# A change to a kernel

A Trainium2 kernel in raw Bass. Each change is traced through the code before it is run; then its result is given, and at the end why.

## The inputs

From the reference program:

~~~python
D_MODEL = 1024
BATCH = 1
SEQ = 1024
DEPTH = 1
DEC_BATCH = 8
DEC_SEQ = 8
PAST_LEN = 1024
PAGE_SIZE = 128
SB_HEADS = 8
SB_HEAD_DIM = 64
SB_WIDTH = SB_HEADS * SB_HEAD_DIM
SB_BLOCK = 128
SB_BIAS_INIT = -6.0
GLA_HEADS = 4
GLA_KEY_DIM = 64
GLA_VAL_DIM = 128
GLA_QK_WIDTH = GLA_HEADS * GLA_KEY_DIM
GLA_V_WIDTH = GLA_HEADS * GLA_VAL_DIM
GLA_GATE_RANK = 16
GLA_GATE_TEMP = 16.0
GLA_CHUNK = 16
MIX_WIDTH = SB_WIDTH + GLA_V_WIDTH
D_FF = 4 * D_MODEL
NORM_EPS = 1e-6
IN_SPLITS = (SB_WIDTH, SB_WIDTH, SB_WIDTH, GLA_QK_WIDTH, GLA_QK_WIDTH, GLA_V_WIDTH, GLA_V_WIDTH, GLA_GATE_RANK)
IN_WIDTH = 3 * SB_WIDTH + 2 * GLA_QK_WIDTH + 2 * GLA_V_WIDTH + GLA_GATE_RANK
kernel_name = "stickbreak_gla_hybrid_step"
_drawn_inputs = setup_inputs
def setup_inputs(seed: int = 0) -> dict:
    key = jax.random.key(seed)
    ks = jax.random.split(key, 24)
    n_pages = PAST_LEN // PAGE_SIZE
    n_used = DEC_BATCH * n_pages
    n_phys = n_used + max(1, n_used // 4)
    f32 = jnp.float32
    nrm = lambda k, s, sc: jax.random.normal(k, s, f32) * sc
    perm = jax.random.permutation(ks[7], n_phys)[:n_used].astype(jnp.int32)
    return {
        "x_prompt": nrm(ks[0], (BATCH, SEQ, D_MODEL), 1.0),
        "x_sample": nrm(ks[1], (DEC_BATCH, DEC_SEQ, D_MODEL), 1.0),
        "c_prompt": nrm(ks[2], (BATCH, D_MODEL), 1.0),
        "c_sample": nrm(ks[3], (DEC_BATCH, D_MODEL), 1.0),
        "cache_k": nrm(ks[4], (DEPTH, n_phys, PAGE_SIZE, SB_HEADS, SB_HEAD_DIM), 1.0),
        "cache_v": nrm(ks[5], (DEPTH, n_phys, PAGE_SIZE, SB_HEADS, SB_HEAD_DIM), 1.0),
        "state_gla": nrm(ks[6], (DEPTH, DEC_BATCH, GLA_HEADS, GLA_KEY_DIM, GLA_VAL_DIM), 0.3),
        "page_table": perm.reshape(DEC_BATCH, n_pages),
        "w_ada": nrm(ks[8], (DEPTH, D_MODEL, 6 * D_MODEL), 0.5 * D_MODEL ** -0.5),
        "b_ada": nrm(ks[9], (DEPTH, 6 * D_MODEL), 0.01),
        "g_mix": 1.0 + nrm(ks[10], (DEPTH, D_MODEL), 0.02),
        "w_in": nrm(ks[11], (DEPTH, D_MODEL, IN_WIDTH), D_MODEL ** -0.5),
        "b_sb": SB_BIAS_INIT + nrm(ks[20], (DEPTH, SB_HEADS), 0.5),
        "w_gla_gate": nrm(ks[12], (DEPTH, GLA_GATE_RANK, GLA_QK_WIDTH), GLA_GATE_RANK ** -0.5),
        "b_gla_gate": nrm(ks[13], (DEPTH, GLA_QK_WIDTH), 0.01),
        "g_gla_out": 1.0 + nrm(ks[14], (DEPTH, GLA_VAL_DIM), 0.02),
        "w_out": nrm(ks[15], (DEPTH, MIX_WIDTH, D_MODEL), MIX_WIDTH ** -0.5),
        "g_ffn": 1.0 + nrm(ks[16], (DEPTH, D_MODEL), 0.02),
        "w_up": nrm(ks[17], (DEPTH, D_MODEL, D_FF), D_MODEL ** -0.5),
        "w_down": nrm(ks[18], (DEPTH, D_FF, D_MODEL), D_FF ** -0.5),
        "g_final": 1.0 + nrm(ks[19], (D_MODEL,), 0.02),
    }
def setup_inputs(seed=0):
    import zlib
    import numpy as np
    out = dict(_drawn_inputs(seed))
    spreads = {}
    factors = {'cache_k': 3.261,
     'b_sb': 7.384,
     'b_gla_gate': 8.0,
     'g_gla_out': 26.539,
     'g_ffn': 6.151,
     'g_final': 7.956}
    for name, (base, spread) in spreads.items():
        noise = np.random.default_rng([zlib.crc32(name.encode()), seed]).standard_normal(out[name].shape)
        drawn = base * np.exp(spread * noise) if base else spread * noise
        out[name] = __import__('jax').numpy.asarray(drawn.astype(out[name].dtype))
    for name, factor in factors.items():
        out[name] = (out[name] * factor).astype(out[name].dtype)
    return out
~~~

## The kernel

This version passes the check below. Parts that the changes do not touch are left out, as marked.

~~~python
from contextlib import ExitStack, contextmanager
import concourse.bass as bass
from concourse import mybir
F32 = mybir.dt.float32
F32R = mybir.dt.float32r
BF16 = mybir.dt.bfloat16
ALU = mybir.AluOpType
ACT = mybir.ActivationFunctionType
P = 128
D = 1024
KD = D // P
TP = 1024
NSEQ, NEW = 8, 8
TS = NSEQ * NEW
# ... lines 15 to 18 left out
HEADS, HD = 8, 64
# ... lines 20 to 29 left out
NMOD = 1 + NSEQ
CHUNKS = [(0, 384), (384, 384), (768, 320)]
SUB = 32
QUAD = 32
ROW_Q, ROW_K, ROW_V = 0, SB, 2 * SB
ROW_QG = 3 * SB
ROW_KG = ROW_QG + GH * GK
ROW_VG = ROW_KG + GH * GK
ROW_RG = ROW_VG + GH * GV
ROW_A = ROW_RG + GH * GV
LAST = IN_W - P
VEC_B = 2 * KD + 3
SH1, SC1, GA1, SH2, SC2, GA2 = range(6)
class Program:
    def __init__(self, nc, io, ctx):
        self.nc, self.io, self.ctx = nc, io, ctx
        self.psum = ctx.enter_context(nc.psum_tensor("psum", [P, 8, 512], F32))
        self.bank = [self.psum[:, i, :] for i in range(8)]
        self.ident = self.sb("ident", [P, P])
        self.ident16 = self.sb("ident16", [P, P], BF16)
# ... lines 50 to 66 left out
        before = self.nc.snapshot_sems()
# ... lines 68 to 79 left out
class Panels:
    def __init__(self, g, ctx, tag, buffers=None):
        self.raw = buffers.raw if buffers else [g.sb(f"{tag}_raw{i}", [P, KD, PANEL], ctx=ctx) for i in range(2)]
# ... lines 83 to 87 left out
    def load(self, dma, src, cols, s):
        dma.dma_start(self.raw[s][:], src[:, cols].rearrange("(k p) c -> p k c", p=P)).then_inc(self.loaded[s], 16)
    def first_hi(self, act):
        act.wait_ge(self.loaded[0], 16)
        act.copy(self.hi[0][:], self.raw[0][:]).then_inc(self.hi_done, 1)
    def first_lo(self, pool):
        pool.wait_ge(self.hi_done, 1)
        pool.tensor_tensor(self.lo[0][:], self.raw[0][:], self.hi[0][:], ALU.subtract).then_inc(self.lo_done, 1)
def condition(pe, g, bank, w, k0, n, cols=slice(0, 512)):
    for k in range(k0, k0 + n):
        q = k % 4 * QUAD
        last = pe.matmul(bank[q:q + QUAD, cols], g.cT[:, k, :], w[:, k - k0, :], start=(k < 4), stop=(k >= 4),
                         skip_group_check=True)
# ... lines 101 to 103 left out
        last = pe.matmul(bank[:, c0 + m * NMOD:c0 + (m + 1) * NMOD], rows[:, m * P:(m + 1) * P], g.gather[:],
                         start=True, stop=True, skip_group_check=True)
    return last
def add_bias(dve, g, bank, c0, tile, n):
    bias = g.vecT[:, VEC_B + tile:VEC_B + tile + n].rearrange("p (m o) -> p m o", o=1).to_broadcast([P, n, NMOD])
# ... lines 109 to 114 left out
def stage_start(g, w_in):
# ... lines 116 to 121 left out
    with ExitStack() as ctx:
# ... lines 123 to 159 left out
        with nc.Block() as block:
# ... lines 161 to 179 left out
            def _(pool):
# ... lines 181 to 188 left out
                pool.tensor_copy(g.ident16[:], g.ident[:]).then_inc(s_const, 1)
# ... lines 190 to 197 left out
            def _(act):
# ... lines 199 to 204 left out
                act.activation(spare[:], cx[:], ACT.Exp, scale=-1.0).then_inc(s_e, 1)
                act.wait_ge(s_eps, 1)
                for i in range(9):
# ... lines 208 to 211 left out
                    act.activation(ss[0:n, i:i + 1], ss[0:n, i:i + 1], ACT.Ln, scale=1.0 / D, bias=g.eps[0:n, :]).then_inc(s_ln, 1)
                    act.wait_ge(s_ln, i + 1)
                    act.activation(ss[0:n, i:i + 1], ss[0:n, i:i + 1], ACT.Exp, scale=-0.5).then_inc(s_rstd, 1)
                w_in.first_hi(act)
                act.wait_ge(s_mod, 2)
                for j, (gi, t0, n, k) in enumerate(steps[:NPR]):
# ... lines 218 to 220 left out
                    for out, done in ((hT_hi[:, k, t0 * P:t0 * P + 512], s_hi), (tmp[j % 3], s_tmp)):
                        act.activation(out, g.bank[j % NB][:], ACT.Identity, scale=g.mul1[:, k, 0:1], bias=g.mod(SH1, k)).then_inc(done, 1)
            @block.vector
            def _(dve):
# ... lines 225 to 228 left out
                dve.tensor_scalar(spare[:], spare[:], 1.0, None, ALU.add).then_inc(s_silu, 1)
# ... lines 230 to 251 left out
                for j, (gi, t0, n, k) in enumerate(steps):
# ... lines 253 to 258 left out
                    else:
# ... lines 260 to 267 left out
                        dve.tensor_tensor(by_seq(t[:, 0:TS]), by_seq(t[:, 0:TS]), seq_row(g.modT[:, SH1 * KD + k, 1:NMOD]),
                                          ALU.add).then_inc(s_dtmp, 1)
# ... lines 270 to 316 left out
def stage_project_in(g, w, hT_hi, hT_lo):
    nc, io = g.nc, g.io
    w_in = io["w_in"][0]
# ... lines 320 to 333 left out
    with ExitStack() as ctx:
# ... lines 335 to 347 left out
        with nc.Block() as block:
            @block.sync
            def _(sp):
# ... lines 351 to 359 left out
                for p in range(NP):
                    if p + 2 < NP:
                        row, n = PANELS[p + 2]
                        sp.wait_ge(w.lo_done, p + 1)
                        sp.dma_start(w.raw[p % 2][:, :, 0:n], w_in[:, row:row + n].rearrange("(k p) c -> p k c", p=P)).then_inc(w.loaded[p % 2], 16)
# ... lines 365 to 387 left out
            def _(pool):
                for p in range(1, NP):
                    n = PANELS[p][1]
                    pool.wait_ge(w.hi_done, p + 1)
                    pool.tensor_tensor(w.lo[p % 2][:, :, 0:n], w.raw[p % 2][:, :, 0:n], w.hi[p % 2][:, :, 0:n],
# ... lines 393 to 428 left out
            def evacuate(eng, copy, mine):
# ... lines 430 to 438 left out
                def group(j):
# ... lines 440 to 449 left out
                    else:
                        n = P if m < NT else TS
                        v, half = divmod(p - V0, 2)
                        copy(vst[v][0:n, m, half * PANEL:(half + 1) * PANEL], g.bank[j % NB][0:n, 0:PANEL]).then_inc(s_ev[mine], 1)
# ... lines 454 to 467 left out
            def _(act):
                def round_hi(p):
# ... lines 470 to 473 left out
                    act.copy(w.hi[p % 2][:, :, 0:n], w.raw[p % 2][:, :, 0:n]).then_inc(w.hi_done, 1)
# ... lines 475 to 480 left out
class PairOperands:
    LO, HI = slice(0, HD), slice(HD, P)
    def __init__(self, g, ctx):
        sb = lambda *a: g.sb(*a, ctx=ctx)
        self.g = g
        self.ones = sb("pa_ones", [P, 512], F32R)
# ... lines 487 to 498 left out
        self.s_c = g.sem("pa_constants")
    def streamed(self, ctx):
# ... lines 501 to 504 left out
        self.later = [sb(f"pa_later{i}", [P, 512], F32R) for i in range(2)]
        self.v = sb("pa_v", [P, NT, SB])
        self.bias = sb("pa_bias_rows", [P, HEADS, P], F32R)
# ... lines 508 to 512 left out
    def load_values(self, sp):
        v = self.g.io["v_prompt"].rearrange("l b (n p) h d -> p (l b n) (h d)", p=P)
        for half in (slice(4, NT), slice(0, 4)):
            sp.dma_start(self.v[:, half, :], v[:, half, :]).then_inc(self.s_v, 16)
    def scale(self, pool, p, slot):
        pool.wait_ge(self.loaded[slot], 32 * (p // 2 + 1))
        pool.tensor_scalar(self.q[slot][:], self.q[slot][:], HD ** -0.5, 0.0, ALU.mult, ALU.add).then_inc(self.scaled, 1)
# ... lines 520 to 535 left out
    def bias_rows(self, dve):
# ... lines 537 to 542 left out
        for r, src in ((0, self.b_hi[:].bitcast(F32)), (32, self.b[:]), (64, self.b_hi[:].bitcast(F32)), (96, self.b[:])):
            row = src[r:r + 1].rearrange("p (h o) -> p h o", o=1).to_broadcast([1, HEADS, P])
            dve.tensor_copy(self.bias[r:r + 1], row).then_inc(self.s_bd, 1)
def stage_project_gla_and_sample_attention(g, prompt):
    nc, io = g.nc, g.io
    w_in = io["w_in"][0]
    TILES = [ROW_QG + i * P for i in range((ROW_VG - ROW_QG) // P)] + [ROW_RG + i * P for i in range((ROW_A - ROW_RG) // P)]
    assert len(TILES) == NSEQ
    NCOL = HEADS * NEW
    with ExitStack() as ctx:
        sb = lambda *a: g.sb(*a, ctx=ctx)
        kpg = [sb(f"sa_k{i}", [P, NPAGE, SB]) for i in range(2)]
        vpg = [sb(f"sa_v{i}", [P, NPAGE, SB]) for i in range(2)]
        kT = sb("sa_kT", [P, 2, 4, P])
        raw = [sb(f"pg_raw{i}", [P, KD, P]) for i in range(2)]
        whi = [sb(f"pg_hi{i}", [P, KD, P], F32R) for i in range(2)]
        wlo = [sb(f"pg_lo{i}", [P, KD, P], F32R) for i in range(2)]
        stg = [sb(f"pg_stage{i}", [P, T]) for i in range(2)]
        vnew = sb("sa_vnew", [TS, SB])
        qnew, knew = (kT[:].rearrange("k j p c -> k (j p c)")[:, i * 4 * TS:(i + 1) * 4 * TS].rearrange("k (p t) -> k p t", p=4)
                             for i in range(2))
        qbd = sb("sa_qbd", [P, NSEQ, 4, QUAD])
        table = ctx.enter_context(nc.sbuf_tensor("sa_table", [1, NSEQ * NPAGE], mybir.dt.int32))
        bsb = sb("sa_bsb", [33, HEADS])
        bst = sb("sa_bias_rows", [33, HEADS // 2, QUAD], F32R)
        ones = prompt.ones[0:33]
        onecol = sb("sa_one_column", [TS, 1])
        negtri = sb("sa_negtri", [TS, TS])
        orows = sb("sa_out_rows", [P, 2, P])
        orow = [orows[:, i, :] for i in range(2)]
        mask16 = orows[0:TS].rearrange("k a b -> k (a b)").bitcast(BF16).rearrange("k (s h q) -> k s h q", s=NSEQ, h=HEADS)
        spn = sb("sa_spn", [TS, NSEQ, 4, QUAD])
        newsum = sb("sa_new_sums", [P, NSEQ])
        wn = sb("sa_wn", [TS, NSEQ, 4, QUAD])
        a = sb("sa_a", [P, NPAGE * P])
        later = sb("sa_later", [P, NPAGE * P])
        w = sb("sa_w", [P, NPAGE, P])
        brow = w[0:33].rearrange("o j r -> o (j r)")[:, 0:512].rearrange("o (j h q) -> o j h q", j=NPAGE, h=HEADS).bitcast(F32R)
        o = g.sample_o
        s_in = g.sem("sa_inputs_loaded")
        s_tab = g.sem("sa_table_loaded")
        s_k = [g.sem(f"sa_k{i}_loaded") for i in range(2)]
        s_v = [g.sem(f"sa_v{i}_loaded") for i in range(2)]
        s_raw = [g.sem(f"pg_raw{i}_loaded") for i in range(2)]
# ... lines 587 to 591 left out
        s_c = g.sem("sa_constants")
        s_cd = g.sem("sa_dve_constants")
        s_kt = g.sem("sa_k_transposed")
        s_kta = g.sem("sa_kT_act_copied")
        s_ktd = g.sem("sa_kT_dve_copied")
        s_qk = g.sem("sa_scored")
        s_zn = g.sem("sa_new_scored")
        s_act = g.sem("sa_act_chain")
        s_sp = g.sem("sa_softplus")
        s_sum = g.sem("sa_later_keys_summed")
        s_x = g.sem("sa_sums_subtracted")
        s_wn = g.sem("sa_new_weights")
        s_ns = g.sem("sa_new_sums_done")
# ... lines 605 to 610 left out
        s_wz = g.sem("sa_weights_zeroed")
        s_oe = g.sem("sa_out_evacuated")
        s_ot = g.sem("sa_out_turned")
        O, ZN = g.bank[6], g.bank[7]
        Z = g.psum[:, 4:6, :].rearrange("r b k -> r (b k)")
# ... lines 616 to 619 left out
            for j in range(NPAGE):
                page = eng.value_load(table[0:1, bass.ds(s * NPAGE + j, 1)], min_val=0, max_val=pool_rows.shape[0] - 1)
                eng.dma_start(pages[:, j, :], pool_rows[bass.ds(page, 1)].rearrange("o p d -> (o p) d")).then_inc(sem, 16)
        with nc.Block() as block:
# ... lines 624 to 629 stand in the diff
                sp.dma_start(bsb[:], io["b_sb"].to_broadcast([33, HEADS])).then_inc(s_in, 16)
                sp.wait_ge(s_tab, 16)
                def k_pages(s, slot):
                    at_least(sp, s_kt, (s - 2) * NPAGE + NPAGE)
                    load_pages(sp, io["cache_k"], kpg[slot], s, s_k[slot])
                def weights(i):
                    at_least(sp, s_lo, i - 1)
                    sp.dma_start(raw[i % 2][:], w_in[:, TILES[i]:TILES[i] + P].rearrange("(k p) c -> p k c", p=P)).then_inc(s_raw[i % 2], 16)
# ... lines 638 to 644 stand in the diff
                    if s + 1 < NSEQ:
                        k_pages(s + 1, (s + 1) % 2)
                    if s > 0:
                        store(s - 1)
                    if s + 2 < NSEQ:
                        weights(s + 2)
# ... lines 651 to 655 left out
            def _(pool):
                pool.memset(qbd[:], 0.0).then_inc(s_c, 1)
                pool.memset(spn[:], 0.0).then_inc(s_c, 1)
                pool.memset(prompt.ones[:].bitcast(F32), 1.0).then_inc(s_c, 1)
                pool.memset(w[0:33], 0.0).then_inc(s_c, 1)
                pool.memset(onecol[:], 1.0).then_inc(s_c, 1)
                pool.memset(negtri[:], -1.0).then_inc(s_c, 1)
                pool.memset(mask16, 0.0).then_inc(s_c, 1)
                pool.wait_ge(s_c, 7)
                pool.affine_select(out=negtri[:], in_=negtri[:], compare_op=ALU.is_ge, fill=0.0, base=0,
                                   pattern=[[-1, TS]], channel_multiplier=1).then_inc(s_c, 1)
                pool.affine_select(out=mask16, in_=mask16, compare_op=ALU.is_ge, fill=NEG, base=0,
                                   pattern=[[-NEW, NSEQ], [0, HEADS], [0, NEW]], channel_multiplier=1).then_inc(s_c, 1)
                pool.memset(wn[:], 0.0).then_inc(s_wz, 1)
                pool.memset(bst[:].bitcast(F32), 0.0).then_inc(s_wz, 1)
                pool.wait_ge(s_c, 9)
                pool.affine_select(out=mask16, in_=mask16, compare_op=ALU.is_gt, fill=NEG, base=0,
# ... lines 673 to 677 left out
                def low(i):
                    pool.wait_ge(s_hi, i + 1)
                    pool.tensor_tensor(wlo[i % 2][:], raw[i % 2][:], whi[i % 2][:], ALU.subtract).then_inc(s_lo, 1)
# ... lines 681 to 683 left out
                for s in range(1, NSEQ):
                    low(s)
                    v_pages(s)
# ... lines 687 to 718 stand in the diff
                                at_least(pe, s_wd if j % 2 else s_wa, s)
                            for p in range(4):
                                last = pe.transpose(TB[j % 2][:, p * P:(p + 1) * P], kpg[slot][:, j, p * P:(p + 1) * P], g.ident[:])
                            last.then_inc(s_kt, 1)
                            pieces(between, 1)
                        if j > 0:
                            i = j - 1
                            pe.wait_ge(s_ktd if i % 2 else s_kta, s * 4 + i // 2 + 1)
                            for p in range(4):
                                last = pe.matmul(Z[p * QUAD:(p + 1) * QUAD, i * P:(i + 1) * P], qbd[:, s, p, :], kT[:, i % 2, p, :],
                                                 start=False, stop=True, skip_group_check=True)
# ... lines 730 to 736 left out
                def turn_out(s, slot):
                    pe.wait_ge(s_oe, s + 1)
                    at_least(pe, s_o, 2 * s)
                    pe.transpose(O[:, (2 + slot) * P:(3 + slot) * P], orow[slot], g.ident[:]).then_inc(s_ot, 1)
                def values(s, slot, between):
                    pe.wait_ge(s_wa, s + 1)
                    pe.wait_ge(s_wd, s + 1)
                    pe.wait_ge(s_wn, 1)
                    pe.wait_ge(s_ns, 1)
                    at_least(pe, s_oe, s - 1)
                    out = O[:, slot * P:(slot + 1) * P]
                    new = wn[:].rearrange("k s p c -> k (s p c)")
                    for p in range(4):
                        q = slice(p * QUAD, (p + 1) * QUAD)
                        pe.matmul(out[q], new[:, bass.ds(s * P + p * QUAD, QUAD)], vnew[:, p * P:(p + 1) * P],
                                  start=True, stop=False, skip_group_check=True)
                    pe.wait_ge(s_v[slot], s // 2 * 128 + 128)
                    for j in range(NPAGE):
                        for p in range(4):
                            q = slice(p * QUAD, (p + 1) * QUAD)
                            last = pe.matmul(out[q], w[:, j, q], vpg[slot][:, j, p * P:(p + 1) * P],
                                             start=False, stop=(j == NPAGE - 1), skip_group_check=True)
                        if j == NPAGE - 1:
                            last.then_inc(s_pv, 1)
                        pieces(between, 2)
                def pieces(of, count):
                    for _ in range(count):
                        next(of, None)
                def dense(i, chunks):
                    for c in chunks:
                        t0, tw = CHUNKS[c]
# ... lines 768 to 773 stand in the diff
                            if k == KD - 1:
                                last.then_inc(s_mm, 1)
                            yield
                for s in range(NSEQ):
                    if s > 0:
                        turn_weights(s - 1)
                    first = dense(s, [0])
# ... lines 781 to 786 stand in the diff
                        values(s - 1, (s - 1) % 2, chunks)
                    pieces(chunks, 2 * KD + 1)
                turn_weights(NSEQ - 1)
# ... lines 790 to 793 left out
            def _(act):
                def chain(z, out, i):
                    act.activation(out, z, ACT.Abs).then_inc(s_act, 1)
                    act.wait_ge(s_act, i * 3 + 1)
                    act.activation(out, out, ACT.Exp, scale=-1.0).then_inc(s_act, 1)
                    act.wait_ge(s_act, i * 3 + 2)
# ... lines 800 to 811 stand in the diff
                    act.copy(w[:, 0:4, :].rearrange("k j r -> k (j r)"), TB[0]).then_inc(s_wa, 1)
                def stay(s, slot):
                    if s > 0:
                        turned_weights(s - 1)
                    for j in range(0, NPAGE, 2):
# ... lines 817 to 824 stand in the diff
                    act.wait_ge(s_x, s + 1)
                    act.activation(a[:], a[:], ACT.Exp).then_inc(s_w, 1)
                def high(i):
                    act.wait_ge(s_raw[i % 2], i // 2 * 16 + 16)
                    at_least(act, s_mm, 3 * (i - 2) + 3)
                    act.copy(whi[i % 2][:], raw[i % 2][:]).then_inc(s_hi, 1)
                for s in range(NSEQ):
# ... lines 832 to 837 stand in the diff
            def _(dve):
                dve.wait_ge(s_in, 64)
                dve.wait_ge(s_c, 7)
                b = bsb[:].rearrange("o (j h q) -> o j h q", j=1, q=1).to_broadcast([33, NPAGE, HEADS, NEW])
                for row in (slice(0, 1), slice(32, 33)):
                    dve.tensor_copy(brow[row], b[row]).then_inc(s_cd, 1)
                dve.wait_ge(s_cd, 2)
                dve.tensor_tensor(brow[32:33], b[32:33], brow[32:33], ALU.subtract).then_inc(s_cd, 1)
                dve.wait_ge(s_wz, 2)
                dve.wait_ge(s_cd, 3)
                for row in (slice(0, 1), slice(32, 33)):
                    dve.tensor_copy(bst[row, :, 0:16], brow[row, 0].rearrange("o (p h) q -> o p (h q)", h=2)).then_inc(s_cd, 1)
                for h in range(2):
                    rows = slice(h * HD, (h + 1) * HD)
# ... lines 852 to 863 stand in the diff
                    for j in range(1, NPAGE, 2):
                        dve.wait_ge(s_kt, s * NPAGE + j + 1)
                        at_least(dve, s_qk, s * NPAGE + j - 1)
                        dve.tensor_copy(kT[:, j % 2].rearrange("k p c -> k (p c)"), TB[1][:]).then_inc(s_ktd, 1)
# ... lines 868 to 870 left out
                    dve.tensor_copy(w[:, 4:8, :].rearrange("k j r -> k (j r)"), TB[1]).then_inc(s_wd, 1)
                def sums(s):
                    dve.wait_ge(s_act, (s + 1) * 3 + 3)
# ... lines 874 to 879 stand in the diff
                    dve.tensor_tensor(a[:], Z, later[:], ALU.subtract).then_inc(s_x, 1)
                def evacuate(i, chunks):
                    for c in chunks:
# ... lines 883 to 886 left out
                def out_rows(s, slot):
                    dve.wait_ge(s_pv, s + 1)
                    dve.tensor_copy(orow[slot], O[:, slot * P:(slot + 1) * P]).then_inc(s_oe, 1)
                def turned(s, slot):
                    dve.wait_ge(s_ot, s + 1)
                    for h in range(2):
                        part = slice(h * HD, (h + 1) * HD)
                        src = O[part, (2 + slot) * P:(3 + slot) * P].rearrange("d (p c) -> d p c", p=4)[:, :, h * NEW:(h + 1) * NEW]
                        to = o[part].rearrange("d p s q -> d p (s q)")[:, :, bass.ds(s * NEW, NEW)]
# ... lines 896 to 901 stand in the diff
                    if s > 0:
                        out_rows(s - 1, (s - 1) % 2)
                    if s > 1:
# ... lines 905 to 909 left out
def stage_prompt_attention(g, ops):
# ... lines 911 to 937 left out
    with ExitStack() as ctx:
# ... lines 939 to 943 left out
        later = ops.later
# ... lines 945 to 948 left out
        s_sp = g.sem("pa_softplus")
# ... lines 950 to 960 left out
        C, O = g.bank[6], g.bank[7]
        Z = g.psum
        def z(u, h):
            n = 2 * (u % NZ)
            return Z[:, n + h.start:n + h.stop, 0:width(u)]
        def ring(t, depth, u, h):
            return t[:, u % depth, h, 0:width(u)]
        with g.nc.Block() as block:
# ... lines 969 to 977 left out
            def _(pool):
                pool.memset(ops.bias[:].bitcast(F32), 0.0).then_inc(ops.s_bz, 1)
# ... lines 980 to 982 left out
            def _(pe):
                def score(u):
# ... lines 985 to 994 left out
                    for h in range(2):
                        done = pe.matmul(g.bank[2 * (u % NZ) + h][:, 0:n], ops.bias[HALF[h], 2 * p + h, :], ops.ones[HALF[h], 0:n],
# ... lines 997 to 999 left out
                    if diagonal:
                        for h in range(2):
                            pe.matmul(g.bank[2 * (u % NZ) + h][:, 0:P], g.ident16[:], g.causal16[:], start=False,
                                      stop=True).then_inc(s_z, 1)
                def subtract_later(u):
                    p, c, j = block_of(u)
                    n = width(u)
                    for h in range(2):
                        out = g.bank[2 * (u % NZ) + h]
                        pe.wait_ge(s_sl, 2 * u + h + 1)
                        pe.matmul(out[:, 0:n], ops.tri[:], sh[:, u % NS, h, 0:n], start=False, stop=False, skip_group_check=True)
                        done = pe.matmul(out[:, 0:n], ops.tri[:], sl[:, u % NS, h, 0:n], start=False, stop=first(u),
                                         skip_group_check=True)
                        if not first(u):
                            x = left(c, j + 1)
                            pe.wait_ge(s_e, carries_before(u))
                            done = pe.matmul(out[:, x - left(c, j):n], ops.spread[:, h, :], later[(carries_before(u) - 1) % 2][:, x:512],
                                             start=False, stop=True, skip_group_check=True)
                        done.then_inc(s_y, 1)
                def carry(u):
# ... lines 1020 to 1024 left out
                    for h in range(2):
                        pe.matmul(C[:, x:512], ops.pick[:, h, :], sh[:, u % NS, h, 0:n], start=(first(u) and h == 0), stop=False,
                                  skip_group_check=True)
                        done = pe.matmul(C[:, x:512], ops.pick[:, h, :], sl[:, u % NS, h, 0:n], start=False, stop=True,
                                         skip_group_check=True)
                    done.then_inc(s_cs, 1)
                def multiply(u):
# ... lines 1032 to 1038 left out
                    for h in range(2):
                        head = (2 * p + h) * HD
                        done = pe.matmul(O[HALF[h], x:512], ops.v[:, j, head:head + HD], w[:, u % NW, h, 0:n], start=first(u),
                                         stop=last(u), skip_group_check=True)
# ... lines 1043 to 1054 left out
            def _(act):
                def chain(u):
                    for h in halves(u):
                        n = 2 * u + h.stop
                        at_least(act, s_sl, n - 2 * NA)
                        act.wait_ge(s_z, n)
                        act.activation(ring(a_, NA, u, h), z(u, h), ACT.Abs).then_inc(s_abs, h.stop - h.start)
                    for h in halves(u):
                        act.wait_ge(s_abs, 2 * u + h.stop)
                        act.activation(ring(a_, NA, u, h), ring(a_, NA, u, h), ACT.Exp, scale=-1.0).then_inc(s_exp, h.stop - h.start)
                    for h in halves(u):
                        act.wait_ge(s_exp, 2 * u + h.stop)
                        act.activation(ring(a_, NA, u, h), ring(a_, NA, u, h), ACT.Ln, bias=1.0).then_inc(s_ln, h.stop - h.start)
                def weights(u):
                    at_least(act, s_pv, multiplied(u - NW))
                    for h in halves(u):
                        act.wait_ge(s_y, 2 * u + h.stop)
                        act.activation(ring(w, NW, u, h), z(u, h), ACT.Exp).then_inc(s_w, h.stop - h.start)
                def carry_hi(u):
# ... lines 1074 to 1077 left out
                    act.copy(later[m % 2][:, x:512], C[:, x:512]).then_inc(s_eh, 1)
                for s in range(TOTAL + 2):
                    if s >= 2:
                        weights(s - 2)
                        carry_hi(s - 2)
                    if s < TOTAL:
                        chain(s)
            @block.vector
            def _(dve):
                def softplus(u, h):
# ... lines 1088 to 1091 left out
                    dve.scalar_tensor_tensor(out=a, in0=z(u, h), scalar=0.0, in1=a, op0=ALU.max, op1=ALU.add).then_inc(s_sp, inc)
                    dve.wait_ge(s_sp, n)
# ... lines 1094 to 1099 left out
                def carry_lo(u):
# ... lines 1101 to 1105 left out
                    dve.tensor_tensor(later[m % 2][rows, x:512], C[rows, x:512], later[m % 2][rows, x:512],
                                      ALU.subtract).then_inc(s_e, 1)
                def output(u):
# ... lines 1109 to 1111 left out
                    dve.tensor_copy(g.op_hi[:, p, cols], O).then_inc(s_oh, 1)
                    dve.wait_ge(s_oh, 2 * p + 2 - c)
                    dve.tensor_tensor(g.op_lo[:, p, cols], O, g.op_hi[:, p, cols], ALU.subtract).then_inc(s_ol, 1)
# ... lines 1115 to 1130 left out
def stage_gla(g):
# ... lines 1132 to 1136 left out
    with ExitStack() as ctx:
# ... lines 1138 to 1194 left out
        s_c = g.sem("gl_constants")
# ... lines 1196 to 1239 left out
        with nc.Block() as block:
            @block.sync
            def _(sp):
# ... lines 1243 to 1256 left out
                def weights(i):
                    at_least(sp, s_am, BEFORE[i] + 1)
                    chunk, m = divmod(i, 4)
                    half, k = divmod(m, 2)
                    c0 = 2 * D + chunk * 512 + half * 256
                    part = io["w_ada"][0][k * 4 * P:(k + 1) * 4 * P, c0:c0 + 256]
                    sp.dma_start(wa[SLOT[i]], part.rearrange("(k p) c -> p k c", p=P)).then_inc(s_wa[SLOT[i]], 16)
# ... lines 1264 to 1327 left out
            def _(act):
                act.wait_ge(s_nb, 1)
                n = 0
                for m in range(2):
                    for c, (t0, tw) in enumerate(CHUNKS):
                        act.wait_ge(s_gate, 3 * m + c + 1)
                        act.activation(nx[:, m, t0:t0 + tw], g.bank[3 * m + c][:, 0:tw], ACT.Identity, scale=-1.0,
                                       bias=negb[:, m:m + 1]).then_inc(s_a, 1)
# ... lines 1336 to 1338 left out
                act.activation(bc[:], bc[:], ACT.Exp, scale=-1.0).then_inc(s_a, 1)
                act.wait_ge(s_a, 8)
                act.activation(bc[:], bc[:], ACT.Ln, bias=1.0).then_inc(s_a, 1)
# ... lines 1342 to 1347 left out
                act.activation(dec[:, :, NT:], bc[:, :, TP + NEW - 1:T:NEW], ACT.Exp, scale=-GATE).then_inc(s_a, 1)
                act.wait_ge(s_d, 5)
                act.activation(kend[:], kend[:], ACT.Exp, scale=GATE).then_inc(s_a, 1)
                act.wait_ge(s_d, 7)
                act.activation(nx[:, :, 0:TP], nx[:, :, 0:TP], ACT.Exp, scale=-GATE).then_inc(s_a, 1)
                act.activation(kinv[:], bc[:, :, TP:T], ACT.Exp, scale=GATE).then_inc(s_a, 1)
                act.activation(nx[:, :, TP:T], bc[:, :, TP:T], ACT.Exp, scale=-GATE).then_inc(s_a, 1)
                def key_exps(i):
                    if i >= 2:
                        act.wait_ge(s_qd, 3 * (i - 1))
                    act.activation(eb[i % 2][:], bc[:, :, tile(i)], ACT.Exp, scale=-GATE).then_inc(s_eb, 1)
                    for m in range(2):
                        act.wait_ge(s_D, 2 * i + m + 1)
                        act.activation(ki[i % 2][:, m], ki[i % 2][:, m], ACT.Exp, scale=GATE).then_inc(s_E, 1)
# ... lines 1362 to 1366 left out
                def norms(i):
# ... lines 1368 to 1373 left out
                    act.activation(rs[0:rows, i], rs[0:rows, i], ACT.Ln, scale=1.0 / GV, bias=g.eps[0:rows, :]).then_inc(s_rl, 1)
                    act.wait_ge(s_rl, i + 1)
                    act.activation(rs[0:rows, i], rs[0:rows, i], ACT.Exp, scale=-0.5).then_inc(s_rs, 1)
                def gate_ln(i):
# ... lines 1378 to 1383 left out
                    act.activation(x, x, ACT.Exp, scale=-1.0).then_inc(s_se, 1)
                    act.wait_ge(s_se, 4 * i + 2)
                    act.activation(x, x, ACT.Ln, bias=1.0).then_inc(s_se, 1)
                def gate_exp(i):
                    x = sr[i % 2][:, :, 0:size(i)]
                    act.wait_ge(s_sd, i + 1)
                    act.activation(x, x, ACT.Exp).then_inc(s_se, 1)
# ... lines 1391 to 1413 left out
            def _(dve):
# ... lines 1415 to 1515 left out
                def state(i):
                    dve.wait_ge(s_ds, i + 1)
                    at_least(dve, s_st, 4 * i)
                    for h in range(GH):
                        r = HALF[h % 2]
                        dve.scalar_tensor_tensor(out=st[r, h, :], in0=st[r, h, :], scalar=dec[r, h // 2, i:i + 1],
                                                 in1=DS[r, h * GV:(h + 1) * GV], op0=ALU.mult, op1=ALU.add).then_inc(s_st, 1)
# ... lines 1523 to 1527 left out
                def sample_states(pair):
                    dve.wait_ge(s_xp, pair + 1)
                    for s in (2 * pair, 2 * pair + 1):
                        for h in range(GH):
                            r = HALF[h % 2]
                            c0 = (s % 2 * 2 + h // 2) * GV
                            dve.scalar_tensor_tensor(out=s0[r, s, h, :], in0=s0[r, s, h, :], scalar=dec[r, h // 2, NT + s:NT + s + 1],
                                                     in1=XP[r, c0:c0 + GV], op0=ALU.mult, op1=ALU.add).then_inc(s_x, 1)
# ... lines 1536 to 1680 left out
class SecondNorm:
# ... lines 1682 to 1698 left out
    def rstd(self, act, c, bank):
        t0, tw = CHUNKS[c]
        act.activation(self.rb[:, t0:t0 + tw], bank[:, 0:tw], ACT.Ln, scale=1.0 / D, bias=self.g.eps[:]).then_inc(self.s_ln, 1)
        act.wait_ge(self.s_ln, c + 1)
        act.activation(self.rb[:, t0:t0 + tw], self.rb[:, t0:t0 + tw], ACT.Exp, scale=-0.5).then_inc(self.s_rb, 1)
# ... lines 1704 to 1717 left out
    def high(self, act, j):
# ... lines 1719 to 1721 left out
        if j % 2:
            act.activation(g.op_hi[:, k, cols], self.xn[j % 4][:, 0:w], ACT.Identity, bias=g.mod(SH2, k)).then_inc(self.s_hi, 1)
# ... lines 1724 to 1760 left out
def stage_project_out_and_norm(g, w, w_mlp, n2):
# ... lines 1762 to 1768 left out
    with ExitStack() as ctx:
# ... lines 1770 to 1772 left out
        ones = g.sb("out_ones", [P, P], ctx=ctx)
# ... lines 1774 to 1776 left out
        s_c = g.sem("out_ones_set")
# ... lines 1778 to 2165 left out
def build(nc, io):
    with ExitStack() as ctx:
# ... lines 2168 to 2170 left out
        with ExitStack() as c:
            ops = PairOperands(g, c)
            with g.part():
                with ExitStack() as early:
                    w_in = Panels(g, early, "in")
# ... lines 2176 to 2197 left out
def kernel(**inputs):
# ... lines 2199 to 2203 left out
    for name in INS:
        a = np.ascontiguousarray(inputs[name])
        arrays[f"in_{name}"] = a
        io[name] = nc.dram_tensor(f"in_{name}", a.shape, mybir.dt.from_np(a.dtype), kind="ExternalInput").ap()
    for name, shape in OUTS:
        io[name] = nc.dram_tensor(name, shape, F32, kind="ExternalOutput").ap()
# ... lines 2210 to 2212 left out
~~~

## The check

Each version is built for the chip and then run in the instruction-level simulator with its race detector on. The run must end, and the outputs must be finite and agree with the reference within bounds. A version can fail by a data race, a semaphore race, a deadlock, NaN or inf, wrong values, a read of memory that it has not written, or a refusal by the build. The simulator fills memory that was never written with NaN and refuses most reads of bytes that still belong to an earlier tile. The race detector takes semaphore waits and drains, with what follows from them, as order. Queue order serves between TensorE's matmuls and transposes, except in the row-tile case below; on another engine it does not order a compute instruction's write after an earlier compute instruction's read, whatever the distance. It also counts as data races, when nothing orders them, two engines on one PSUM bank and 32-partition quadrant, reads included; two matmuls from different row tiles of one tiling mode into one bank and quadrant; and two Pool instructions in which different Q7 cores both read or both write the same 16 partitions, the cores being counted from each operand's start partition. A wait on an engine's compute instruction covers its earlier compute instructions. Most reads of SBUF or PSUM bytes last written under another tensor's name are refused, padding included.

## Change 1, to the kernel above

~~~diff
--- before.py
+++ after.py
@@ -624,6 +624,7 @@
             @block.sync
             def _(sp):
                 sp.dma_start(table[:], io["page_table"].rearrange("s (o n) -> o (s n)", o=1)).then_inc(s_tab, 16)
+                sp.dma_start(raw[0][:], w_in[:, TILES[0]:TILES[0] + P].rearrange("(k p) c -> p k c", p=P)).then_inc(s_raw[0], 16)
                 sp.dma_start(vnew[:], io["v_sample"].rearrange("l s t h d -> (l s t) (h d)")).then_inc(s_in, 16)
                 for t, row in ((qnew, ROW_Q), (knew, ROW_K)):
                     sp.dma_start(t, g.projT[row:row + SB, TP:T].rearrange("(m p) t -> p m t", p=P)).then_inc(s_in, 16)
@@ -638,7 +639,6 @@
                 def store(i):
                     sp.wait_ge(s_ev, 3 * i + 3)
                     sp.dma_start(g.projT[TILES[i]:TILES[i] + P, :], stg[i % 2][:]).then_inc(s_st[i % 2], 16)
-                weights(0)
                 k_pages(0, 0)
                 weights(1)
                 for s in range(NSEQ):
@@ -687,32 +687,40 @@
                 prompt.constants(pool)
             @block.tensor
             def _(pe):
-                pe.wait_ge(s_in, 64)
-                pe.wait_ge(s_c, 10)
-                pe.wait_ge(s_cd, 7)
-                bias = brow.rearrange("o j h q -> o (j h q)")
-                pe.matmul(ZN[0:TS, :], ones[:, 0:TS].bitcast(F32), bias.bitcast(F32), start=True, stop=False, skip_group_check=True)
-                zn = ZN[0:TS, :].rearrange("k (s p c) -> k p s c", s=NSEQ, p=4)
-                for p in range(4):
-                    pe.matmul(zn[:, p], knew[:, p, :], qbd[:, :, p, 0:16],
-                              start=False, stop=False, skip_group_check=True)
-                pe.matmul(ZN[0:TS, :], g.ident16[0:TS, 0:TS], mask16.rearrange("p s h q -> p (s h q)"),
-                          start=False, stop=True, skip_group_check=True).then_inc(s_zn, 1)
-                pe.wait_ge(s_sp, 1)
-                pe.matmul(ZN[0:TS, :], negtri[:], spn[:, :, :, 0:16].rearrange("k s p c -> k (s p) c"),
-                          start=False, stop=True, skip_group_check=True).then_inc(s_zn, 1)
-                for s in range(NSEQ):
-                    last = pe.matmul(O[:, s:s + 1], spn[:, s].rearrange("k p c -> k (p c)"), onecol[:], start=True, stop=True,
-                                     skip_group_check=True)
-                last.then_inc(s_zn, 1)
+                def new_scores():
+                    pe.wait_ge(s_in, 64)
+                    pe.wait_ge(s_c, 10)
+                    bias = brow.rearrange("o j h q -> o (j h q)")
+                    pe.matmul(ZN[0:TS, :], ones[:, 0:TS].bitcast(F32), bias.bitcast(F32), start=True, stop=False, skip_group_check=True)
+                    zn = ZN[0:TS, :].rearrange("k (s p c) -> k p s c", s=NSEQ, p=4)
+                    for p in range(4):
+                        pe.matmul(zn[:, p], knew[:, p, :], qbd[:, :, p, 0:16],
+                                  start=False, stop=False, skip_group_check=True)
+                    pe.matmul(ZN[0:TS, :], g.ident16[0:TS, 0:TS], mask16.rearrange("p s h q -> p (s h q)"),
+                              start=False, stop=True, skip_group_check=True).then_inc(s_zn, 1)
+                def new_sums():
+                    pe.wait_ge(s_sp, 1)
+                    pe.matmul(ZN[0:TS, :], negtri[:], spn[:, :, :, 0:16].rearrange("k s p c -> k (s p) c"),
+                              start=False, stop=True, skip_group_check=True).then_inc(s_zn, 1)
+                    for s in range(NSEQ):
+                        last = pe.matmul(O[:, s:s + 1], spn[:, s].rearrange("k p c -> k (p c)"), onecol[:], start=True, stop=True,
+                                         skip_group_check=True)
+                    last.then_inc(s_zn, 1)
                 def score(s, between):
                     slot = s % 2
                     at_least(pe, s_x, s)
                     pe.wait_ge(s_k[slot], s // 2 * 128 + 128)
-                    for half in range(2):
-                        pe.matmul(Z[:, half * 512:half * 512 + 512], bst[:].rearrange("o p c -> o (p c)"), ones, start=True, stop=False,
-                                  skip_group_check=True)
+                    def bias_scores():
+                        for half in range(2):
+                            pe.matmul(Z[:, half * 512:half * 512 + 512], bst[:].rearrange("o p c -> o (p c)"), ones, start=True, stop=False,
+                                      skip_group_check=True)
                     for j in range(NPAGE + 1):
+                        if j == 1 and s == 0:
+                            pe.wait_ge(s_cd, 7)
+                            bias_scores()
+                            new_scores()
+                        elif j == 0 and s > 0:
+                            bias_scores()
                         if j < NPAGE:
                             at_least(pe, s_ktd if j % 2 else s_kta, s * 4 + j // 2)
                             if j < 2:
@@ -768,6 +776,8 @@
                         if c == 0:
                             pe.wait_ge(s_lo, i + 1)
                         at_least(pe, s_ev, 3 * i + c - 2)
+                        if i == 0 and c == 2:
+                            pe.wait_ge(s_wn, 1)
                         for k in range(KD):
                             last = three_products(pe, DB[c][:, 0:tw], whi[i % 2][:, k, :], wlo[i % 2][:, k, :],
                                                   g.op_hi[:, k, t0:t0 + tw], g.op_lo[:, k, t0:t0 + tw], k, KD)
@@ -781,6 +791,9 @@
                     score(s, first)
                     pieces(first, KD + 1)
                     chunks = dense(s, [1, 2])
+                    if s == 0:
+                        pieces(chunks, KD)
+                        new_sums()
                     if s > 1:
                         turn_out(s - 2, s % 2)
                     if s > 0:
@@ -800,12 +813,11 @@
                     act.activation(out, out, ACT.Ln, bias=1.0).then_inc(s_act, 1)
                 act.wait_ge(s_raw[0], 16)
                 act.copy(whi[0][:], raw[0][:]).then_inc(s_hi, 1)
-                act.wait_ge(s_zn, 1)
-                chain(ZN[0:TS, :], a[0:TS, 0:512], 0)
-                act.wait_ge(s_zn, 2)
-                act.wait_ge(s_wz, 1)
-                act.activation(wn[:, :, :, 0:16].rearrange("k s p c -> k (s p) c"), ZN[0:TS, :].rearrange("k (x c) -> k x c", c=16),
-                               ACT.Exp).then_inc(s_wn, 1)
+                def new_weights():
+                    act.wait_ge(s_zn, 2)
+                    act.wait_ge(s_wz, 1)
+                    act.activation(wn[:, :, :, 0:16].rearrange("k s p c -> k (s p) c"), ZN[0:TS, :].rearrange("k (x c) -> k x c", c=16),
+                                   ACT.Exp).then_inc(s_wn, 1)
                 def turned_weights(s):
                     act.wait_ge(s_wt, 2 * s + 1)
                     at_least(act, s_pv, s)
@@ -817,8 +829,12 @@
                         act.wait_ge(s_kt, s * NPAGE + j + 1)
                         at_least(act, s_qk, s * NPAGE + j - 1)
                         act.copy(kT[:, j % 2].rearrange("k p c -> k (p c)"), TB[0][:]).then_inc(s_kta, 1)
+                    if s == 0:
+                        act.wait_ge(s_zn, 1)
+                        chain(ZN[0:TS, :], later[0:TS, 0:512], 0)
                     act.wait_ge(s_qk, s * NPAGE + NPAGE)
-                    act.wait_ge(s_sp, s + 1)
+                    if s > 0:
+                        act.wait_ge(s_sp, s + 1)
                     at_least(act, s_wt, 2 * s)
                     chain(Z, a[:], s + 1)
                 def weights(s, slot):
@@ -832,6 +848,8 @@
                     stay(s, s % 2)
                     if s + 1 < NSEQ:
                         high(s + 1)
+                    if s == 0:
+                        new_weights()
                     weights(s, s % 2)
                 turned_weights(NSEQ - 1)
             @block.vector
@@ -852,12 +870,11 @@
                     src = qnew[rows].rearrange("k p (s q) -> k p s q", s=NSEQ)
                     dve.tensor_scalar(qbd[rows, :, :, h * NEW:(h + 1) * NEW].rearrange("k s p q -> k p s q"), src, HD ** -0.5, None,
                                       ALU.mult).then_inc(s_cd, 1)
-                dve.wait_ge(s_act, 3)
-                x = lambda t: t.rearrange("k (x c) -> k x c", c=16)
-                dve.scalar_tensor_tensor(out=spn[:, :, :, 0:16].rearrange("k s p c -> k (s p) c"), in0=x(ZN[0:TS, :]), scalar=0.0,
-                                         in1=x(a[0:TS, 0:512]), op0=ALU.max, op1=ALU.add).then_inc(s_sp, 1)
-                dve.wait_ge(s_zn, 3)
-                dve.tensor_copy(newsum[:], O[:, 0:NSEQ]).then_inc(s_ns, 1)
+                def new_softplus():
+                    dve.wait_ge(s_act, 3)
+                    x = lambda t: t.rearrange("k (x c) -> k x c", c=16)
+                    dve.scalar_tensor_tensor(out=spn[:, :, :, 0:16].rearrange("k s p c -> k (s p) c"), in0=x(ZN[0:TS, :]), scalar=0.0,
+                                             in1=x(later[0:TS, 0:512]), op0=ALU.max, op1=ALU.add).then_inc(s_sp, 1)
                 def keys(s):
                     if s > 0:
                         turned_weights(s - 1)
@@ -874,6 +891,8 @@
                     dve.scalar_tensor_tensor(out=a[:], in0=Z, scalar=0.0, in1=a[:], op0=ALU.max, op1=ALU.add).then_inc(s_sp, 1)
                     dve.wait_ge(s_sp, s + 2)
                     if s == 0:
+                        dve.wait_ge(s_zn, 3)
+                        dve.tensor_copy(newsum[:], O[:, 0:NSEQ]).then_inc(s_ns, 1)
                         dve.wait_ge(s_ns, 1)
                     dve.tensor_tensor_scan(later[:, ::-1], a[:, ::-1], a[:, ::-1], newsum[:, s:s + 1], ALU.add, ALU.max).then_inc(s_sum, 1)
                     dve.wait_ge(s_sum, s + 1)
@@ -896,6 +915,8 @@
                         dve.tensor_copy(to, src).then_inc(s_o, 1)
                 for s in range(NSEQ):
                     keys(s)
+                    if s == 0:
+                        new_softplus()
                     evacuate(s, [0])
                     sums(s)
                     evacuate(s, [1, 2])
~~~

### Trace

1. The diff, hunk by hunk.
   - SP: the load of `raw[0]` moves to just after the table load. It touches `raw[0]` and `s_raw[0]`.
   - SP: `weights(0)` goes.
   - PE: the new-key block becomes `new_scores` and `new_sums` (ZN bank 7, O bank 6, `s_zn`). `bias_scores` moves inside the page loop, to j = 1 for s = 0.
   - PE: `dense` waits `s_wn` before chunk 2 of i = 0.
   - PE: `pieces(chunks, KD)` and `new_sums()` are added at s = 0.
   - ACT: the new-key chain leaves the head of the queue, and `new_weights` becomes a function.
   - ACT: at s = 0, `chain(ZN..., later[0:TS, 0:512], 0)` follows the `kT` copies, and the `s_sp` wait applies only for s > 0.
   - ACT: `new_weights()` follows `high(1)`.
   - DVE: `new_softplus` becomes a function and reads `later` instead of `a`.
   - DVE: the copy to `newsum` moves into `sums(0)`.
   - DVE: `new_softplus()` runs after `keys(0)`.

2. SP. The moved load is the same as `weights(0)`, whose guard `at_least(sp, s_lo, i - 1)` asks for −1. It increments `s_raw[0]` by 16, and only one load of slot 0 precedes `weights(2)`. ACT waits 16. This closes.

3. Deadlock around `s_zn`, `s_sp`, `s_wn`.
   - PE at s = 0: transposes j = 0 give `s_kt` 1. At j = 1 it waits `s_cd` 7. DVE gives 2 + 1 + 2 + 2 = 7, needing only `s_in`, `s_c`, `s_wz`. `new_scores` then gives `s_zn` 1.
   - ACT copies j = 0, 2, 4, 6 and then waits `s_zn` 1. Its chain gives `s_act` 3.
   - DVE copies the odd pages, waits `s_act` 3 and gives `s_sp` 1.
   - PE finishes `score(0)`. `pieces(chunks, KD)` calls `next` 8 times, each yielding after one k, so it stops after k = 7 of chunk 1 and never reaches the `s_wn` wait of chunk 2. `new_sums` then passes with `s_sp` 1 and gives `s_zn` 3.
   - ACT's second chain waits `s_qk` 8, which PE has given. `high(1)` needs `s_mm` 0. `new_weights` gives `s_wn` 1, which chunk 2 awaits.
   - DVE's `sums(0)` waits `s_act` 6 and `s_zn` 3; both arrive. No cycle appears.

4. `later` in place of `a`. ACT's chain 0 writes `later[0:64, 0:512]` and DVE reads it after `s_act` 3. The scan in `sums(0)` overwrites `later` on DVE after `dve.wait_ge(s_sp, s + 2)`, so after the earlier read on that engine is complete. ACT's chain 1 writes `a`, which no longer has an earlier reader, so dropping `s_sp` 1 there is harmless. The bytes of `later` are written under that name first.

5. Banks. ZN is bank 7, and the new guard before chunk 2 suggests that `DB[2]` shares it; the definition is left out. `new_weights` reads ZN after `s_zn` 2, and PE waits `s_wn` 1 before the chunk. The columns O[:, 0:8] are read by DVE after `s_zn` 3, and `values(0)` waits `s_ns` 1 before writing O. These close.

6. What did the removed position at the head of the PE queue order? Formerly all of `new_scores`' matmuls, with the waits `s_in` 64 and `s_cd` 7, came before the first `last.then_inc(s_kt, 1)`. A wait on `s_kt` 1 thus covered every read of the operands. Now transposes j = 0 come first. The operands of `new_scores` are `brow`, `ones`, `knew`, `qbd`, `mask16` and `g.ident16`.
   - `brow` is the first 33 partitions of `w`. `w` is rewritten by `turned_weights(0)` after `s_wt`, which PE raises long afterwards. Closed.
   - `mask16` lies in `orows`, written by `out_rows` after `s_pv`. Closed.
   - `knew` and `qnew` need their addresses.

7. Where do `qnew` and `knew` live? `kT = sb("sa_kT", [P, 2, 4, P])` has 2·4·128 = 1024 elements per partition, flattened as (j p c). Slice i is `[i * 4 * TS:(i + 1) * 4 * TS]` with TS = 64, so `qnew` is elements 0–255 and `knew` is 256–511. `kT[:, 0]` is elements 0–511. Both tensors lie wholly in the half that page 0's copy overwrites.

8. Who overwrites them, and after what? ACT's queue now holds `act.copy(whi[0][:], raw[0][:])` and then, in `stay(0)` at j = 0, `act.wait_ge(s_kt, 1)`, `at_least(act, s_qk, -1)`, and `act.copy(kT[:, 0]..., TB[0][:])`. `s_kt` reaches 1 on PE after `pe.wait_ge(s_k[0], 128)` and four transposes. Those transposes read only `kpg[0]` and `g.ident`; their guards `at_least(..., 0)` hold nothing back.

9. Does anything order that copy after the reads of `knew`? The read is `pe.matmul(zn[:, p], knew[:, p, :], ...)` at j = 1, issued after the increment to `s_kt` 1. ACT waits on nothing PE does after it: `s_zn` 1 is awaited only after all four copies. The engines run independently and, as the Trainium skill's architecture page says, synchronise only through semaphores. The write and the read are therefore unordered. Could PE's own later wait on `s_kta` 1 help? It puts Z's matmul after the copy and says nothing of `knew`.

10. The same copy against DVE and DMA. DVE reads `qnew` in `dve.tensor_scalar(qbd[rows...], src, ...)`, which raises `s_cd` 6 and 7; ACT never waits `s_cd`, and PE waits it only after `s_kt` 1. The DMAs that write `qnew` and `knew` signal `s_in`, which neither ACT nor the first transposes await. The DVE pair is unordered too. Page 1's copy writes elements 512–1023 and is harmless.

11. Weighing. No cycle and no illegal operand was found, and the `later`, ZN and O accesses are ordered. The unordered overwrite of `kT[:, 0]` against the reads of `knew` and `qnew` exists on every schedule. Wrong scores for the new keys could follow if the copy lands first, but the detector should report the race itself. The forecast is a data race on `sa_kT`.

Verdict before the run: it fails with a data race (chance of passing: 4 in 100).

### Result

The version failed with a data race.

~~~text
RaceCondition: Single-core race (core 0)
WRITE(sa_kT) without proper synchronization with prior op READ(sa_kT) which is DVE instruction #112, but this WRITE is only synchronized with DVE instructions through #106.
Prior Instruction I-6421 : DVE TensorScalarPtr out=[dt.float32@sa_qbd_set:[[1024, 64], [32, 4], [128, 8], [1, 8]]] in=[dt.float32@sa_kT_set:[[1024, 64], [1, 256]], 0.125] op0=AluOpType.mult reverse0=False op1=AluOpType.bypass reverse1=False apply_transpose=False is_tensor_scalar_addr=False is_scalar_tensor_tensor=False is_tensor_tensor_scan=False negate_second_output=False  update:S[sa_dve_constants]++1
Current Instruction I-6185 : ACT TensorCopy wait:S[sa_k_transposed]>=1 out=[dt.float32@sa_kT_set:[[1024, 128], [1, 512]]] in=[dt.float32@psum_set:[[4096, 128], [1, 512]]]  update:S[sa_kT_act_copied]++1
~~~

## Trying a fix

Step 10 found it: DVE #112, scaling `qnew` by 0.125 over 256 elements, is unordered before ACT's 512-element `sa_kT` copy at `s_kt` 1, synchronized only through #106. Moving `qnew` and `knew` into `kT[:, 1]` uses `s_kt` 2, behind `s_cd` 7 and `new_scores`.

~~~diff
--- before.py
+++ after.py
@@ -561,5 +561,5 @@
         vnew = sb("sa_vnew", [TS, SB])
         qnew, knew = (kT[:].rearrange("k j p c -> k (j p c)")[:, i * 4 * TS:(i + 1) * 4 * TS].rearrange("k (p t) -> k p t", p=4)
-                             for i in range(2))
+                             for i in range(2, 4))
         qbd = sb("sa_qbd", [P, NSEQ, 4, QUAD])
         table = ctx.enter_context(nc.sbuf_tensor("sa_table", [1, NSEQ * NPAGE], mybir.dt.int32))
~~~

The slices become elements 512–767 and 768–1023, exactly within `kT`, so no space is added. Page 0's copy misses them. Page 1's DVE copy waits `s_kt` 2, raised after PE's `s_cd` 7 wait and the `knew` reads; `s_in` 64 covers the DMA writes. No wait is added, so no new cycle. The remaining risk is a hidden second fault, perhaps around `s_act` or a bank whose definition is left out. Chance of passing: 88 in 100.

The patched version passed the check.

The run confirms that moving the views to `kT[:, 1]` cures the fault; the patched version was not run on a chip. The change keeps its order: page 0's transposes still come before `new_scores` on PE's queue, and page 0's copy still waits for nothing in `new_scores`, though nothing orders it before them either. Another place is ACT: by the printed waits, a wait for `s_zn` 1 before page 0's copy would order it too, but hold that copy behind the new scores; it was not run.

## Why change 1 failed

A buffer in SBUF may be overwritten by a compute instruction only after waits or drains, with what follows from them, that cover its loads and its readers. The Trainium skill's architecture page says that engines synchronise only through semaphores. Before the change, `s_kt` 1 stood behind PE's `s_cd` 7 wait and the `knew` matmuls, and ACT's `s_zn` waits stood ahead of the copies. A chip is exposed too: an early copy would replace queries or keys.

The trace in hindsight. The forecast before the run was right. Steps 7 to 10 decided it; step 9's `knew` pair is real, though the message reports another. Step 6 names PE's old order but omits ACT's own waits for `s_zn` 1 and 2, which also stood before the copies. Step 5 guessed at `DB[2]`, whose definition is left out. The patched version keeps the new order, and its pass bears out, in the simulator, step 3 on deadlock and steps 4 and 5 on `later` and the banks.

To carry over. When a block is moved behind other work on its queue, find which buffers its operands alias, and check that the next writer of those bytes is still ordered, by its own wait or through other engines, after the block's reads and after the completion of the loads that fill them.
